# A change to a kernel

A Trainium2 kernel in Tile for eight cores. Each change is traced through the code before it is run; then its result is given, and at the end why.

## The inputs

From the reference program:

~~~python
D_MODEL = 1024
BATCH = 1
SEQ = 1024
DEPTH = 2
CHUNK = 64
Q_BLOCK = 128
HEAD_DIM = 64
ROPE_THETA = 10000.0
EPS = 1e-6
N_HEADS_TOTAL = D_MODEL // HEAD_DIM
SB_HEADS = N_HEADS_TOTAL // 4
SB_WIDTH = SB_HEADS * HEAD_DIM
SW_HEADS = N_HEADS_TOTAL // 2
SW_KV_HEADS = SW_HEADS // 4
SW_WINDOW = 128
SW_WINDOW_CHUNKS = SW_WINDOW // CHUNK
SW_WIDTH = SW_HEADS * HEAD_DIM
ML_HEADS = N_HEADS_TOTAL // 4
ML_NOPE = HEAD_DIM
ML_ROPE = HEAD_DIM // 2
ML_V = HEAD_DIM
ML_Q_RANK = D_MODEL // 4
ML_KV_RANK = D_MODEL // 8
ML_WIDTH = ML_HEADS * ML_V
MIX_WIDTH = SB_WIDTH + SW_WIDTH + ML_WIDTH
D_FF = 4 * D_MODEL
IN_SB = 3 * SB_WIDTH
IN_SW = SW_WIDTH + 2 * SW_KV_HEADS * HEAD_DIM
IN_ML = ML_Q_RANK + ML_KV_RANK + ML_ROPE
IN_WIDTH = IN_SB + IN_SW + IN_ML
kernel_name = "hybrid_stickbreak_swa_mla_block"
_drawn_inputs = setup_float32
def setup_float32(seed: int = 0) -> dict:
    key = jax.random.key(0)
    ks = jax.random.split(key, 16)
    def nrm(k, shape, scale):
        return jax.random.normal(k, shape, jnp.float32) * scale
    def gain(k, shape):
        return 1.0 + 0.02 * jax.random.normal(k, shape, jnp.float32)
    return {
        "x": nrm(ks[0], (BATCH, SEQ, D_MODEL), 1.0),
        "attn_norm": gain(ks[1], (DEPTH, D_MODEL)),
        "w_in": nrm(ks[2], (DEPTH, D_MODEL, IN_WIDTH), D_MODEL ** -0.5),
        "mla_q_norm": gain(ks[3], (DEPTH, ML_Q_RANK)),
        "mla_kv_norm": gain(ks[4], (DEPTH, ML_KV_RANK)),
        "w_mla_uq": nrm(ks[5], (DEPTH, ML_Q_RANK, ML_HEADS * (ML_NOPE + ML_ROPE)), ML_Q_RANK ** -0.5),
        "w_mla_ukv": nrm(ks[6], (DEPTH, ML_KV_RANK, ML_HEADS * (ML_NOPE + ML_V)), ML_KV_RANK ** -0.5),
        "sink_logits": nrm(ks[7], (DEPTH, SW_HEADS), 0.5),
        "group_norm": gain(ks[8], (DEPTH, MIX_WIDTH)),
        "w_out": nrm(ks[9], (DEPTH, MIX_WIDTH, D_MODEL), MIX_WIDTH ** -0.5),
        "mlp_norm": gain(ks[10], (DEPTH, D_MODEL)),
        "w_mlp_in": nrm(ks[11], (DEPTH, D_MODEL, D_FF), D_MODEL ** -0.5),
        "w_mlp_out": nrm(ks[12], (DEPTH, D_FF, D_MODEL), D_FF ** -0.5),
        "final_norm": gain(ks[13], (D_MODEL,)),
    }
def setup_float32(seed=0):
    import zlib
    import numpy as np
    out = dict(_drawn_inputs(seed))
    spreads = {}
    factors = {'mla_q_norm': 8.0,
     'mla_kv_norm': 4.655,
     'sink_logits': 8.0,
     'group_norm': 3.171,
     'mlp_norm': 3.036,
     'final_norm': 2.711}
    for name, (base, spread) in spreads.items():
        noise = np.random.default_rng([zlib.crc32(name.encode()), seed]).standard_normal(out[name].shape)
        drawn = base * np.exp(spread * noise) if base else spread * noise
        out[name] = __import__('jax').numpy.asarray(drawn.astype(out[name].dtype))
    for name, factor in factors.items():
        out[name] = (out[name] * factor).astype(out[name].dtype)
    return out
def setup_inputs():
    return {k: jnp.asarray(v).astype(jnp.bfloat16) for k, v in setup_float32(0).items()}
~~~

## The kernel

This version passes the check below. Parts that the changes do not touch are left out, as marked.

~~~python
import numpy as np
import ml_dtypes
import concourse.bass as bass
from concourse import mybir
BF = mybir.dt.bfloat16
F32 = mybir.dt.float32
HF = mybir.dt.float16
AF = mybir.ActivationFunctionType
OP = mybir.AluOpType
AX = mybir.AxisListType
EPS = 1e-6
ALL = ("core_a", "core_b", "hbm")
GROUPS = [list(range(8))]
NEG = -30000.0
# ... lines 15 to 22 left out
def _const_tables():
    i = np.arange(128)
    ident = np.eye(128)
# ... lines 26 to 35 left out
    perm128 = np.zeros((128, 128))
    perm128[:64, :64] = perm(64)
    perm128[64:, 64:] = perm(64)
    permml = np.zeros((128, 128))
# ... lines 40 to 42 left out
    for h in range(2):
# ... lines 44 to 49 left out
        ml = np.where(kc <= lim, 0.0, NEG)
        half.append(np.concatenate([sb, ml], axis=1))
# ... lines 52 to 62 left out
    rope = np.stack([csw, ssw, cml, sml], axis=1)
    rope = rope.reshape(128, 4, 8, 128).transpose(2, 0, 1, 3).reshape(8 * 128, 512)
    return common, half, rope
def kernel(tc, ins, outs):
    nc = tc.nc
    bf = ml_dtypes.bfloat16
    common_np, half_np, rope_np = _const_tables()
# ... lines 70 to 76 stand in the diff
        def bank(b, shape=(128, 512), dt=F32, name="bank"):
            return pp.tile(list(shape), dt, tag=f"b{b}", name=name)
        x_tok = ap.tile([128, 1024], BF, name="x_tok")
        nc.sync.dma_start(out=x_tok[:], in_=ins["x"][0])
        common = cp.tile([128, 10, 128], HF, name="common")
        nc.sync.dma_start(out=common[:], in_=common_d[:, :].rearrange("p (a b) -> p a b", b=128))
        ident = common[:, 0, :]
        negtri, negones = common[:, 1, :], common[:, 2, :]
        ones, o128, o256, o512, o1024 = (common[:, j, :] for j in range(3, 8))
        perm128, permml = common[:, 8, :], common[:, 9, :]
        exp_set = [S.preload_act_table_set("natural_log_exp_and_others")]
# ... lines 88 to 98 left out
        epst = cp.tile([128, 1], F32, name="epst")
        nc.vector.memset(epst[:], EPS)
        half = cp.tile([128, 320], HF, name="half")
        rope = cp.tile([128, 4, 128], F32, name="rope")
# ... lines 103 to 106 left out
        sbmask, mlmask = half[:, 0:64], half[:, 64:320]
        Wml, Wsb, Wsw, Wuq, Wukv, Wo, W1, W2 = [], [], [], [], [], [], [], []
        NS = mybir.DependencyInfo(mybir.DependencyClass.NoSync, mybir.DependencyReason.DATA)
        def after(a, b):
            tc.add_manual_dep(a.ins, b.ins.name, NS, reason="order")
        def act_exp(*a, **k):
            i = S.activation(*a, **k)
            after(i, exp_set[0])
            return i
# ... lines 116 to 148 left out
        def feed(src=None):
            if pending:
                for o, i in pending.pop(0):
                    load(o, i, src)
# ... lines 153 to 158 left out
        PIECES = [(0, 32), (32, 32), (64, 32), (96, 32)]
# ... lines 160 to 163 left out
        X = []
        for p, (c, n) in enumerate(PIECES):
            X.append(ap.tile([128, 8, n], F32, tag=f"x{p}", name=f"x{p}"))
# ... lines 167 to 169 left out
        gains = cp.tile([128, 64], F32, name="gains")
        V.tensor_copy(gains[:], gps[:])
        gO = cp.tile([64, L, 16], F32, name="gO")
        for q in range(2):
            V.tensor_copy(gO[:].rearrange("p l (k q) -> p q (l k)", q=2)[:, q], gains[64 * q:64 * q + 64, 32:48])
        sinkb = cp.tile([128, 2], F32, name="sinkb")
        sink8 = cp.tile([128, 2], F32, name="sink8")
        def load_sinks():
            sps = bank(5, (128, 2), F32, "sps")
# ... lines 179 to 188 stand in the diff
            view = lg[:, 0:n]
            if len(out.shape) == 3:
                view = view.rearrange("p (a b) -> p a b", b=128)
            act_exp(view, ms, AF.Ln, bias=epst[:])
            act_exp(out, view, AF.Exp, scale=-0.5)
        def a2a(pairs, stream, pattern="R p S f -> S p R f", rep=None):
            with tc.collective(replica_groups=GROUPS, shared_outs=[o for o, _ in pairs], sems=1, stream=stream) as cc:
                (recv,) = cc.sems
                inc = 0
                for o, i in pairs:
                    if rep:
                        inc += cc.remote_dma_broadcast_einops(o, i, remote_sem=recv, repeat=rep)
                    else:
                        inc += cc.remote_dma_broadcast_einops(o, i, remote_sem=recv, rearrange=pattern)
                cc.wait_inc(recv, inc, acquire=[o for o, _ in pairs])
        o1024b = cp.tile([128, 128], BF, name="o1024b")
        V.tensor_copy(o1024b[:], o1024)
        def scaled(src, col, n, name):
# ... lines 207 to 220 stand in the diff
            def __init__(self, l):
                self.l = l
                self.h = []
                self.s_ml = ap.tile([96, 8, 128], HF, tag="s_ml", name="s_ml")
                self.s_mlq = ap.tile([96, 8, 64], HF, tag="s_mlq", name="s_mlq")
                self.s_vml = ap.tile([128, 8, 64], HF, tag="s_vml", name="s_vml")
                self.s_sb = ap.tile([64, 8, 192], HF, tag="s_sb", name="s_sb")
                self.s_vsb = ap.tile([128, 8, 64], HF, tag="s_vsb", name="s_vsb")
                self.s_sw = ap.tile([64, 8, 256], HF, tag="s_sw", name="s_sw")
                self.s_vsw = ap.tile([128, 8, 64], HF, tag="s_vsw", name="s_vsw")
                self.swq = self.sbv = None
                self.lat = bank(6, (128, 4, 128), F32, "lat")
# ... lines 233 to 245 stand in the diff
                for m in range(3):
                    for k in range(8):
                        T.matmul(self.lat[:, m, c:c + n], Wml[l][:, k, 128 * m:128 * m + 128], hT[:, k, :], start=(k == 0), stop=(k == 7))
                for k in range(8):
                    T.matmul(self.lat[64:96, 3, c:c + n], Wml[l][:, k, 384:416], hT[:, k, :], start=(k == 0), stop=(k == 7))
                for m in range(4):
                    for k in range(8):
                        T.matmul(self.sbp[:, m, c:c + n], Wsb[l][:, k, 128 * m:128 * m + 128], hT[:, k, :], start=(k == 0), stop=(k == 7))
            def sv(self, i=-1):
                l = self.l
                if self.sbv is None:
                    self.sbv = bank(2, (128, 256), F32, "sbv")
                c, n, hT = self.h[i]
                for k in range(8):
                    T.matmul(self.sbv[c:c + n, :], hT[:, k, :], Wsb[l][:, k, 512:768], start=(k == 0), stop=(k == 7))
            def sw(self, i=-1):
# ... lines 262 to 265 left out
                c, n, hT = self.h[i]
# ... lines 267 to 273 left out
            def latents(self):
                l, lat = self.l, self.lat
                sql = tp.tile([128, 3, 128], BF, tag="sql", name="sql")
                S.activation(sql[:], lat[:, 0:3, :], AF.Square)
                self.kra = kra = tp.tile([96, 2, 128], HF, tag="kra", name="kra")
                V.tensor_tensor(kra[64:96, 0, :], lat[64:96, 3, :], rope[64:96, 2, :], OP.mult)
                V.tensor_tensor(kra[64:96, 1, :], lat[64:96, 3, :], rope[64:96, 3, :], OP.mult)
                lms = bank(5, (128, 2, 128), F32, "lms")
# ... lines 282 to 303 stand in the diff
                return r_sb, r_vsb
            def up(self):
                l, cT = self.l, self.cT
                qml = bank(3, (128, 4, 128), F32, "qml")
                for j in range(4):
                    for k in range(2):
                        T.matmul(qml[0:96, j, :], Wuq[l][:, k, 96 * j:96 * j + 96], cT[:, k, :], start=(k == 0), stop=(k == 1))
# ... lines 311 to 452 stand in the diff
                    T.matmul(oc[:, 64:128], r_vsw[:, r, :], ptw[i][:, r % 4, 64:128], start=True, stop=True, skip_group_check=True)
                    T.matmul(oc[:, 0:64], vwin[:, r, :], ptw[i][:, r % 4, 0:64], start=True, stop=True, skip_group_check=True)
                S.copy(o_sw[:, 4 * i:4 * i + 4, :], osw[0:64])
# ... lines 456 to 492 stand in the diff
                    nn = 64 * (8 - kk)
                    T.matmul(zv[kb][:, n - nn:n], negones, sp[:, kk, 512 - nn:512], start=False, stop=False, skip_group_check=True)
                T.matmul(zv[kb], negtri, sp[:, kb, 512 - n:512], start=False, stop=True, skip_group_check=True)
                return act_exp(wt[:, kb, 512 - n:512], zv[kb], AF.Exp, scale=0.125)
            sqo = ap.tile([64, 16, 128], BF, tag="s_sw", name="sqo")
            rg = tp.tile([128, 3, 128], HF, tag="rg", name="rg")
# ... lines 499 to 518 stand in the diff
                    for m in range(8):
# ... lines 520 to 538 stand in the diff
                T.matmul(osb[0:64, 512 - n:512], r_vsb[:, kb, :], wt[:, kb, 512 - n:512], start=(kb == 0), stop=(kb == 7), skip_group_check=True)
# ... lines 540 to 556 stand in the diff
                T.matmul(oml[0:64, c:512], r_vml[:, kb, :], pt[:, kb, c:512], start=(kb == 0), stop=(kb == 7), skip_group_check=True)
# ... lines 558 to 565 stand in the diff
                xg.append(ap.tile([128, 8, n], BF, tag=f"xg{p}", name=f"xg{p}"))
                hx.append(hxa[:, p])
                V.tensor_tensor(xg[p][:], wps[p // 2][:, :, c % 64:c % 64 + n], X[p][:], OP.add)
# ... lines 569 to 578 stand in the diff
            def mlp_norm():
                sq = tp.tile([128, 8, 128], BF, tag="sq", name="sq_mlp")
                for p, (c, n) in enumerate(PIECES):
                    S.activation(sq[:, :, c:c + n], x1[p][:], AF.Square)
# ... lines 583 to 588 left out
            def mlp_in(p):
                c, n = PIECES[p]
                nt = 8 * n
                hm = ap.tile([128, 4, nt], BF, tag=f"hm{p % 2}", name="hm")
                for m in range(4):
                    hp = bank(m % 2, name="hp")
                    for k in range(8):
                        T.matmul(hp[:, 0:nt].rearrange("p (r f) -> p r f", f=n), W1[l][:, k, 128 * m:128 * m + 128], hx[p][:, :, k, :], start=(k == 0), stop=(k == 7))
                    rl = tp2.tile([128, 512], BF, tag="rl", name="rl")
                    S.activation(rl[:, 0:nt], hp[:, 0:nt], AF.Relu)
                    h_i = V.tensor_tensor(hm[:, m, :], rl[:, 0:nt], rl[:, 0:nt], OP.mult)
# ... lines 600 to 606 stand in the diff
                yr = yra[:, p]
                for m2 in range(4):
                    yp = bank(2 + m2 % 2, name="yp")
                    for mm in range(2):
                        m = 2 * m2 + mm
                        for k in range(4):
                            T.matmul(yp[:, mm * nt:mm * nt + nt], W2[l][:, k, 128 * m:128 * m + 128], hm[:, k, :], start=(k == 0), stop=(k == 3))
                    dst = ys[:, :, 2 * m2:2 * m2 + 2, :].rearrange("p r m f -> p m r f")
                    src = yp[:, 0:2 * nt].rearrange("p (m r f) -> p m r f", m=2, f=n)
                    if m2 % 2:
# ... lines 617 to 622 stand in the diff
                red = bank(4, name="red")
                for r in range(8):
                    T.matmul(red[:, 0:8 * n], identb[:], yra[:, p, r, :], start=(r == 0), stop=(r == 7))
                dl = tp2.tile([128, 8, n], F32, tag="pe", name="dl")
                V.tensor_tensor(dl[:], red[:, 0:8 * n].rearrange("p (m f) -> p m f", f=n), r2[:, c:c + n].unsqueeze(1).to_broadcast([128, 8, n]), OP.mult)
                X[p] = ap.tile([128, 8, n], F32, tag=f"x{p}", name=f"x{p}")
                return V.tensor_tensor(X[p][:], dl[:], x1[p][:], OP.add)
            if l + 1 == L:
                oall = wp.tile([128, 8, 1024], BF, tag="wo", name="oall")
# ... lines 632 to 638 stand in the diff
                for k in range(8):
                    T.transpose(ops[0:n, k, :], oT[:, k, :], identb[:])
                ofin = ap.tile([128, 1024], BF, tag=f"ofin{p % 2}", name="ofin")
                S.copy(ofin[c:c + n, 0:512], ops[0:n, 0:4].rearrange("p k f -> p (k f)"))
                V.tensor_copy(ofin[c:c + n, 512:1024], ops[0:n, 4:8].rearrange("p k f -> p (k f)"))
                a2a([(oall[c:c + n], ofin[c:c + n, :])], f"ag{p}", rep="R p f -> S p R f")
                nc.sync.dma_start(out=outs[0][0].rearrange("(r p) d -> p r d", p=128)[c:c + n], in_=oall[c:c + n])
            last = l + 1 == L
            hm = mlp_in(0)
            mlp_out(0, hm)
            mlp_norm()
            hm = mlp_in(1)
            mlp_out(1, hm)
            hm = mlp_in(2)
            reduce_piece(0)
            if last:
                final_piece(0)
            mlp_out(2, hm)
            hm = mlp_in(3)
# ... lines 658 to 680 stand in the diff
~~~

## The check

Each version is built for the chip and then run in the instruction-level simulator with its race detector on. The run must end, and the outputs must be finite and agree with the reference within bounds. A version can fail by a data race, a semaphore race, a deadlock, NaN or inf, wrong values, a read of memory that it has not written, or a refusal by the build. The simulator fills memory that was never written with NaN and refuses most reads of bytes that still belong to an earlier tile. Tile gives a tile its slot at its first write; tiles of one tag take their slots in the order in which the code first writes them, while other ready work may be reordered; a deadlock over slots is found when the kernel is built.

## Change 1, to the kernel above

~~~diff
--- before.py
+++ after.py
@@ -70,7 +70,19 @@
     common_d = nc.inline_tensor(common_np.astype(np.float16), name="k_common")
     half_d = nc.inline_tensor(half_np.astype(np.float16), name="k_half")
     rope_d = nc.inline_tensor(rope_np.astype(np.float32), name="k_rope")
-    V, S, T, G = nc.vector, nc.scalar, nc.tensor, nc.gpsimd
+    pinned = [False]
+    class Ordered:
+        def __init__(self, eng):
+            self.eng = eng
+        def __getattr__(self, name):
+            fn = getattr(self.eng, name)
+            def call(*a, **k):
+                i = fn(*a, **k)
+                if pinned[0]:
+                    tc.keep_in_program_order(i)
+                return i
+            return call
+    V, S, T, G = Ordered(nc.vector), Ordered(nc.scalar), Ordered(nc.tensor), nc.gpsimd
     with tc.sbuf_pool(name="const", bufs=1) as cp, tc.sbuf_pool(name="wts", bufs=1) as wp, \
             tc.sbuf_pool(name="act", bufs=1) as ap, tc.sbuf_pool(name="tmp", bufs=1) as tp, tc.sbuf_pool(name="tmp2", bufs=2) as tp2, \
             tc.psum_pool(name="ps", bufs=1) as pp:
@@ -179,10 +191,9 @@
             T.matmul(sps[:], ones[0:1, :], sink1[:], start=True, stop=True)
             V.tensor_copy(sinkb[:], sps[:])
             V.tensor_scalar(sink8[:], sps[:], 8.0, None, OP.mult)
-        pin = tc.keep_in_program_order
         def fold_w1(l):
             for k in range(8):
-                pin(V.tensor_scalar(W1[l][:, k, :], W1[l][:, k, :], gains[:, 16 + 8 * l + k:17 + 8 * l + k], None, OP.mult))
+                tc.keep_in_program_order(nc.vector.tensor_scalar(W1[l][:, k, :], W1[l][:, k, :], gains[:, 16 + 8 * l + k:17 + 8 * l + k], None, OP.mult))
         def rsqrt_eps(out, ms):
             n = int(np.prod(out.shape[1:]))
             lg = tp.tile([128, 256], F32, tag="lg", name="lg")
@@ -207,14 +218,17 @@
             t = tp2.tile([128, 8, n], F32, tag="xgn", name=name)
             V.tensor_tensor(t[:], src, gains[:, col:col + 8].unsqueeze(2).to_broadcast([128, 8, n]), OP.mult)
             return t
-        def piece_rstd(x, p, n, b, name):
-            sq = tp2.tile([128, 8, n], BF, tag="sqp", name="sqp_" + name)
-            S.activation(sq[:], x[:], AF.Square)
-            ps = bank(b, (128, 128), F32, "ms_" + name)
+        def joint_rstd(ps, b, name):
+            c, n = PIECES[ps[0]][0], sum(PIECES[p][1] for p in ps)
+            sq = tp2.tile([128, 8, n], BF, tag=f"sqp{n}", name="sqp_" + name)
+            for p in ps:
+                o = PIECES[p][0] - c
+                S.activation(sq[:, :, o:o + PIECES[p][1]], X[p][:], AF.Square)
+            ps_ = bank(b, (128, 128), F32, "ms_" + name)
             for k in range(8):
-                T.matmul(ps[:, 0:n], o1024, sq[:, k, :], start=(k == 0), stop=(k == 7))
-            rs = tp2.tile([128, 2, n], F32, tag="rs", name="rs_" + name)
-            act_exp(rs[:, 0, :], ps[:, 0:n], AF.Ln, bias=epst[:])
+                T.matmul(ps_[:, 0:n], o1024, sq[:, k, :], start=(k == 0), stop=(k == 7))
+            rs = tp2.tile([128, 2, n], F32, tag=f"rs{n}", name="rs_" + name)
+            act_exp(rs[:, 0, :], ps_[:, 0:n], AF.Ln, bias=epst[:])
             act_exp(rs[:, 1, :], rs[:, 0, :], AF.Exp, scale=-0.5)
             return rs[:, 1, :]
         class Proj:
@@ -233,13 +247,13 @@
                 self.sbp = bank(7, (128, 4, 128), F32, "sbp")
             def norm(self, ps):
                 c, n = PIECES[ps[0]][0], sum(PIECES[p][1] for p in ps)
-                hT = ap.tile([128, 8, n], HF, tag=f"hT{ps[0]}_{n}", name=f"hT{ps[0]}")
+                hT = ap.tile([128, 8, n], HF, tag=f"hT{ps[0]}", name=f"hT{ps[0]}")
                 self.h.append((c, n, hT))
-                for p in ps:
-                    pc, pn = PIECES[p]
-                    xs = scaled(X[p][:], 8 * self.l, pn, "xs")
-                    r = piece_rstd(X[p], p, pn, 5, "attn")
-                    V.tensor_tensor(hT[:, :, pc - c:pc - c + pn], xs[:], r.unsqueeze(1).to_broadcast([128, 8, pn]), OP.mult)
+                xs = [scaled(X[p][:], 8 * self.l, PIECES[p][1], "xs") for p in ps]
+                r = joint_rstd(ps, 5, "attn")
+                for p, x in zip(ps, xs):
+                    o, pn = PIECES[p][0] - c, PIECES[p][1]
+                    V.tensor_tensor(hT[:, :, o:o + pn], x[:], r[:, o:o + pn].unsqueeze(1).to_broadcast([128, 8, pn]), OP.mult)
             def qk(self, i=-1):
                 l = self.l
                 c, n, hT = self.h[i]
@@ -282,22 +296,28 @@
                 T.matmul(lms[:, 0, :], o256, sql[:, 0, :], start=True, stop=False)
                 T.matmul(lms[:, 0, :], o256, sql[:, 1, :], start=False, stop=True)
                 T.matmul(lms[:, 1, :], o128, sql[:, 2, :], start=True, stop=True)
-                lr = tp.tile([128, 2, 128], F32, tag="lr", name="lr")
-                rsqrt_eps(lr[:], lms[:])
+                self.lms = lms
+            def lat_norm(self):
+                self.lr = tp.tile([128, 2, 128], F32, tag="lr", name="lr")
+                rsqrt_eps(self.lr[:], self.lms[:])
+            def lat_out(self):
+                l, lat = self.l, self.lat
                 self.cT = cT = tp.tile([128, 3, 128], HF, tag="cT", name="cT")
                 for m, gc, li in ((0, 48 + 2 * l, 0), (1, 49 + 2 * l, 0), (2, 52 + l, 1)):
-                    V.scalar_tensor_tensor(cT[:, m, :], lat[:, m, :], gains[:, gc:gc + 1], lr[:, li, :], OP.mult, OP.mult)
-            def send_sb(self):
-                sbp, sbv = self.sbp, self.sbv
+                    V.scalar_tensor_tensor(cT[:, m, :], lat[:, m, :], gains[:, gc:gc + 1], self.lr[:, li, :], OP.mult, OP.mult)
+            def evac_sb(self):
+                sbp = self.sbp
                 sview = self.s_sb[:].rearrange("p (t q h) f -> p t q h f", t=2, q=2)
                 for par in range(2):
                     r0 = 64 * par
                     S.copy(sview[:, :, par, :, 128:192], sbp[r0:r0 + 64, 0:2, :].rearrange("p t (h f) -> p t h f", h=2))
-                    for hh in range(2):
-                        V.tensor_copy(sview[:, :, par, hh, 0:128], sbp[r0:r0 + 64, 2:4, :])
+                    V.tensor_copy(sview[:, :, par, 0, 0:128], sbp[r0:r0 + 64, 2:4, :])
+                kview = self.s_sb[:].rearrange("p (j h) f -> p j h f", h=2)
+                V.tensor_copy(kview[:, :, 1, 0:128], kview[:, :, 0, 0:128])
+            def send_sb(self):
                 vv = self.s_vsb[:].rearrange("p (j h) f -> p j h f", h=2)
-                for hh in range(2):
-                    S.copy(vv[:, :, hh, :], sbv[:].rearrange("p (j f) -> p j f", f=64))
+                S.copy(vv[:, :, 0, :], self.sbv[:].rearrange("p (j f) -> p j f", f=64))
+                V.tensor_copy(vv[:, :, 1, :], vv[:, :, 0, :])
                 r_sb = ap.tile([64, 8, 192], HF, tag="r_sb", name="r_sb")
                 r_vsb = ap.tile([128, 8, 64], HF, tag="r_vsb", name="r_vsb")
                 a2a([(r_sb[:], self.s_sb[:]), (r_vsb[:], self.s_vsb[:])], "sb")
@@ -311,142 +331,172 @@
                 kml = bank(4, (128, 4, 128), F32, "kml")
                 for j in range(4):
                     T.matmul(kml[0:64, j, :], Wukv[l][:, 128 * j:128 * j + 64], cT[:, 2, :], start=True, stop=True)
-                vml = bank(5, (128, 256), F32, "vml")
+                vml = bank(2, (128, 256), F32, "vml")
                 T.matmul(vml[:].rearrange("p (j f) -> p j f", f=64), cT[:, 2, :], Wukv[l][:].rearrange("p (j f) -> p j f", f=128)[:, :, 64:128], start=True, stop=True)
-                self.qml, self.kml, self.vml = qml, kml, vml
-            def send_ml(self):
-                qml, kml, vml, kra = self.qml, self.kml, self.vml, self.kra
-                s_ml, s_mlq, s_vml = self.s_ml, self.s_mlq, self.s_vml
-                qa = tp.tile([96, 4, 128], HF, tag="qa", name="qa")
-                qb = tp.tile([96, 4, 128], HF, tag="qb", name="qb")
-                V.tensor_tensor(qb[64:96], qml[64:96], rope[64:96, 3:4, :].to_broadcast([32, 4, 128]), OP.mult)
-                V.tensor_tensor(qa[:], qml[0:96], rope[0:96, 2:3, :].to_broadcast([96, 4, 128]), OP.mult)
-                vv = s_vml[:].rearrange("p (j h) f -> p j h f", h=2)
-                for hh in range(2):
-                    S.copy(vv[:, :, hh, :], vml[:].rearrange("p (j f) -> p j f", f=64))
                 krp = bank(5, (128, 128), F32, "krp")
-                T.matmul(krp[64:96], ident[64:96, 64:96], kra[64:96, 0, :], start=True, stop=False)
-                T.matmul(krp[64:96], permml[64:96, 64:96], kra[64:96, 1, :], start=False, stop=True)
-                qrp = bank(3, (128, 4, 128), F32, "qrp")
-                T.matmul(qrp[0:96], ident[0:96, 0:96], qa[:], start=True, stop=False)
-                T.matmul(qrp[0:96], permml[64:96, 0:96], qb[64:96], start=False, stop=True)
-                mview = s_ml[:].rearrange("p (j h) f -> p j h f", h=2)
-                for hh in range(2):
-                    V.tensor_copy(mview[0:64, :, hh, 0:128], kml[0:64])
-                S.copy(s_ml[64:96, :, 0:128], krp[64:96].unsqueeze(1).to_broadcast([32, 8, 128]))
-                S.copy(s_mlq[:].rearrange("p (j h) f -> p j h f", h=2), qrp[0:96].rearrange("p j (h f) -> p j h f", h=2))
-                r_ml = ap.tile([96, 8, 128], HF, tag="r_ml", name="r_ml")
-                r_mlq = ap.tile([96, 8, 64], HF, tag="r_mlq", name="r_mlq")
-                r_vml = ap.tile([128, 8, 64], HF, tag="r_vml", name="r_vml")
-                a2a([(r_ml[:], s_ml[:]), (r_mlq[:], s_mlq[:]), (r_vml[:], s_vml[:])], "ml")
-                return r_ml, r_mlq, r_vml
-            def send_sw(self):
-                swq, swkv, s_sw, s_vsw = self.swq, self.swkv, self.s_sw, self.s_vsw
-                wa = tp.tile([128, 5, 128], HF, tag="wa", name="wa")
-                wb = tp.tile([128, 5, 128], HF, tag="wb", name="wb")
+                T.matmul(krp[64:96], ident[64:96, 64:96], self.kra[64:96, 0, :], start=True, stop=False)
+                T.matmul(krp[64:96], permml[64:96, 64:96], self.kra[64:96, 1, :], start=False, stop=True)
+                self.qml, self.kml, self.vml, self.krp = qml, kml, vml, krp
+            def sw_rope(self):
+                swq, swkv = self.swq, self.swkv
+                self.wa = wa = tp.tile([128, 5, 128], HF, tag="wa", name="wa")
+                self.wb = wb = tp.tile([128, 5, 128], HF, tag="wb", name="wb")
                 for dst, ti in ((wa, 0), (wb, 1)):
                     V.tensor_tensor(dst[:, 0:4, :], swq[:], rope[:, ti:ti + 1, :].to_broadcast([128, 4, 128]), OP.mult)
                 for dst, ti in ((wa, 0), (wb, 1)):
                     V.tensor_tensor(dst[:, 4, :], swkv[:, 0, :], rope[:, ti, :], OP.mult)
+            def sw_rot(self):
+                wa, wb, s_sw, s_vsw = self.wa, self.wb, self.s_sw, self.s_vsw
                 wview = s_sw[:].rearrange("p (t q) f -> p t q f", q=2)
-                for g in range(2):
-                    S.copy(s_vsw[:, 4 * g:4 * g + 4, :], swkv[:, 1, 64 * g:64 * g + 64].unsqueeze(1).to_broadcast([128, 4, 64]))
-                qrots = [bank(b, (128, 4, 128), F32, "qrot") for b in (7, 6)]
+                for par, b in ((0, 7), (1, 6)):
+                    c0 = 64 * par
+                    qrot = bank(b, (128, 4, 128), F32, "qrot")
+                    T.matmul(qrot[0:64], ident[:, c0:c0 + 64], wa[:, 0:4, :], start=True, stop=False)
+                    T.matmul(qrot[0:64], perm128[:, c0:c0 + 64], wb[:, 0:4, :], start=False, stop=True)
+                    S.copy(wview[:, :, par, 0:128], qrot[0:64])
                 krot = bank(0, (128, 2, 128), F32, "krot")
-                for par in range(2):
-                    c0 = 64 * par
-                    T.matmul(qrots[par][0:64], ident[:, c0:c0 + 64], wa[:, 0:4, :], start=True, stop=False)
-                    T.matmul(qrots[par][0:64], perm128[:, c0:c0 + 64], wb[:, 0:4, :], start=False, stop=True)
-                    S.copy(wview[:, :, par, 0:128], qrots[par][0:64])
                 for par in range(2):
                     c0 = 64 * par
                     T.matmul(krot[0:64, par, :], ident[:, c0:c0 + 64], wa[:, 4, :], start=True, stop=False)
                     T.matmul(krot[0:64, par, :], perm128[:, c0:c0 + 64], wb[:, 4, :], start=False, stop=True)
-                for g in range(2):
-                    V.tensor_copy(s_sw[:, 4 * g:4 * g + 4, 128:256], krot[0:64, g:g + 1, :].to_broadcast([64, 4, 128]))
+                gv = s_sw[:].rearrange("p (g i) f -> p g i f", g=2)
+                V.tensor_copy(gv[:, :, 0, 128:256], krot[0:64, 0:2, :])
+                V.tensor_copy(gv[:, :, 1:4, 128:256], gv[:, :, 0:1, 128:256].to_broadcast([64, 2, 3, 128]))
+            def sw_v(self):
+                gv = self.s_vsw[:].rearrange("p (g i) f -> p g i f", g=2)
+                S.copy(gv[:, :, 0, :], self.swkv[:, 1, :].rearrange("p (g f) -> p g f", g=2))
+                V.tensor_copy(gv[:, :, 1:4, :], gv[:, :, 0:1, :].to_broadcast([128, 2, 3, 64]))
+            def send_sw(self):
                 r_sw = ap.tile([64, 8, 256], HF, tag="r_sw", name="r_sw")
                 r_vsw = ap.tile([128, 8, 64], HF, tag="r_vsw", name="r_vsw")
-                a2a([(r_sw[:], s_sw[:]), (r_vsw[:], s_vsw[:])], "sw")
+                a2a([(r_sw[:], self.s_sw[:]), (r_vsw[:], self.s_vsw[:])], "sw")
                 return r_sw, r_vsw
+            def ml_rope(self):
+                qml = self.qml
+                self.qa = qa = tp.tile([96, 4, 128], HF, tag="qa", name="qa")
+                self.qb = qb = tp.tile([96, 4, 128], HF, tag="qb", name="qb")
+                V.tensor_tensor(qb[64:96], qml[64:96], rope[64:96, 3:4, :].to_broadcast([32, 4, 128]), OP.mult)
+                V.tensor_tensor(qa[:], qml[0:96], rope[0:96, 2:3, :].to_broadcast([96, 4, 128]), OP.mult)
+            def ml_k(self):
+                s_ml, s_vml = self.s_ml, self.s_vml
+                S.copy(s_ml[64:96, 0, 0:128], self.krp[64:96])
+                mview = s_ml[:].rearrange("p (j h) f -> p j h f", h=2)
+                V.tensor_copy(mview[0:64, :, 0, 0:128], self.kml[0:64])
+                V.tensor_copy(mview[0:64, :, 1, 0:128], mview[0:64, :, 0, 0:128])
+                V.tensor_copy(s_ml[64:96, 1:8, :], s_ml[64:96, 0:1, :].to_broadcast([32, 7, 128]))
+            def ml_v(self):
+                vv = self.s_vml[:].rearrange("p (j h) f -> p j h f", h=2)
+                S.copy(vv[:, :, 0, :], self.vml[:].rearrange("p (j f) -> p j f", f=64))
+                V.tensor_copy(vv[:, :, 1, :], vv[:, :, 0, :])
+            def ml_rot(self):
+                qrp = bank(3, (128, 4, 128), F32, "qrp")
+                T.matmul(qrp[0:96], ident[0:96, 0:96], self.qa[:], start=True, stop=False)
+                T.matmul(qrp[0:96], permml[64:96, 0:96], self.qb[64:96], start=False, stop=True)
+                S.copy(self.s_mlq[:].rearrange("p (j h) f -> p j h f", h=2), qrp[0:96].rearrange("p j (h f) -> p j h f", h=2))
+            def send_ml(self):
+                r_ml = ap.tile([96, 8, 128], HF, tag="r_ml", name="r_ml")
+                r_mlq = ap.tile([96, 8, 64], HF, tag="r_mlq", name="r_mlq")
+                r_vml = ap.tile([128, 8, 64], HF, tag="r_vml", name="r_vml")
+                a2a([(r_ml[:], self.s_ml[:]), (r_mlq[:], self.s_mlq[:]), (r_vml[:], self.s_vml[:])], "ml")
+                return r_ml, r_mlq, r_vml
+        def table(name, behind):
+            pre = S.preload_act_table_set(name)
+            for i in behind:
+                after(pre, i)
+            return pre
+        pinned[0] = True
         pr = Proj(0)
-        for ps in ((0, 1), (2, 3)):
-            pr.norm(ps)
-            pr.qk()
+        pr.norm((0, 1))
+        pr.norm((2, 3))
+        pr.qk(0)
+        pr.qk(1)
+        pr.sv(0)
         for l in range(L):
+            pr.latents()
+            pr.sv()
+            pr.evac_sb()
+            pr.lat_norm()
             if l == 0:
-                pr.sv(0)
-                pr.sv(1)
-                pr.latents()
-                r_sb, r_vsb = pr.send_sb()
                 pr.sw(0)
-                pr.sw(1)
-            else:
-                pr.sv()
-                pr.latents()
-                r_sb, r_vsb = pr.send_sb()
-                pr.sw()
-            pr.up()
+            r_sb, r_vsb = pr.send_sb()
+            pr.sw()
+            pr.lat_out()
+            pr.sw_rope()
             if l == 0:
                 load_sinks()
-            r_sw, r_vsw = pr.send_sw()
-            r_ml, r_mlq, r_vml = pr.send_ml()
+            pr.up()
+            pr.sw_v()
+            pr.ml_rope()
             pending.extend(chunks_out(l))
             rO = ap.tile([64, 16, 128], HF, tag="rO", name="rO")
             offs = [(0, 0), (1, 0), (2, 0), (3, 0), (4, 0), (3, 320), (2, 384), (1, 448)]
-            zb = [bank(i, name=f"z{i}") for i in range(5)]
-            zv = [zb[b_][:, o_:o_ + 64 * (8 - kb)] for kb, (b_, o_) in enumerate(offs)]
-            for kb in (1, 7, 2, 6, 3, 5, 4, 0):
-                z = zv[kb]
-                T.matmul(z.rearrange("p (r f) -> p r f", f=64), r_sb[:, kb, 0:128], r_sb[:, kb:8, 128:192], start=(kb < 5), stop=False, skip_group_check=True)
-                T.matmul(z[:, 0:64], ident, sbmask, start=False, stop=True, skip_group_check=True)
+            zb, zv = {}, {}
+            def sb_scores(kbs):
+                for kb in kbs:
+                    b_, o_ = offs[kb]
+                    if b_ not in zb:
+                        zb[b_] = bank(b_, name=f"z{b_}")
+                    zv[kb] = z = zb[b_][:, o_:o_ + 64 * (8 - kb)]
+                    T.matmul(z.rearrange("p (r f) -> p r f", f=64), r_sb[:, kb, 0:128], r_sb[:, kb:8, 128:192], start=(kb < 5), stop=False, skip_group_check=True)
+                    T.matmul(z[:, 0:64], ident, sbmask, start=False, stop=True, skip_group_check=True)
             spw = ap.tile([128, 2, 8, 512], HF, tag="ys", name="spw")
             sp, wt = spw[:, 0], spw[:, 1]
+            def softplus(kbs):
+                for kb in kbs:
+                    n = 64 * (8 - kb)
+                    i = S.activation(sp[:, kb, 512 - n:512], zv[kb], AF.Softplus, scale=0.125)
+                    after(i, exp_set[0])
+                    sps_i.append(i)
             sps_i = []
-            for kb in (7, 6, 5, 4, 3, 2, 1, 0):
-                n = 64 * (8 - kb)
-                sps_i.append(S.activation(sp[:, kb, 512 - n:512], zv[kb], AF.Softplus, scale=0.125))
-            pre = S.preload_act_table_set("natural_log_exp_and_others")
-            for i_ in sps_i:
-                after(i_, exp_set[0])
-                after(pre, i_)
-            exp_set[0] = pre
+            pr.sw_rot()
+            r_sw, r_vsw = pr.send_sw()
+            pr.ml_k()
+            pr.ml_v()
+            pr.ml_rot()
+            r_ml, r_mlq, r_vml = pr.send_ml()
+            sb_scores((1, 7, 2, 6, 3, 5, 4, 0))
+            softplus((7, 6, 5, 4, 3, 2, 1, 0))
+            exp_set[0] = table("natural_log_exp_and_others", sps_i)
             for i_ in (0, 3, 5, 7):
                 feed(sps_i[i_])
             vwin = tp.tile([128, 8, 64], HF, tag="vwin", name="vwin")
             G.memset(vwin[64:128, 0, :], 0.0)
             G.tensor_copy(vwin[0:64, :, :], r_vsw[0:64, :, :])
             G.tensor_copy(vwin[64:128, 1:8, :], r_vsw[64:128, 0:7, :])
-            smx = [tp.tile([128, 4], F32, tag=f"smx{i}", name="smx") for i in range(2)]
+            smx = [tp.tile([128, 2, 4], F32, tag=f"smx{i}", name="smx") for i in range(2)]
             ssum = [tp.tile([128, 3, 4], F32, tag=f"ssum{i}", name="ssum") for i in range(2)]
-            sub = [tp.tile([128, 4, 128], F32, tag=f"sub{i}", name="sub") for i in range(2)]
             pwn = [tp.tile([128, 4, 128], HF, tag=f"pwn{i}", name="pwn") for i in range(2)]
             ptw = [tp.tile([128, 4, 128], HF, tag=f"ptw{i}", name="ptw") for i in range(2)]
             o_sw = ap.tile([64, 8, 128], HF, tag="o_sw", name="o_sw")
+            swb = [None, None]
             def sw_scores(i):
-                swb = bank(6 + i, (128, 4, 128), F32, f"sw{i}")
+                swb[i] = bank(6 + i, (128, 4, 128), F32, f"sw{i}")
                 for r in range(4 * i, 4 * i + 4):
-                    sc = swb[:, r % 4, :]
+                    sc = swb[i][:, r % 4, :]
                     T.matmul(sc[64:128, :], r_sw[:, r, 64:128], r_sw[:, r, 128:256], start=True, stop=True, skip_group_check=True)
                     T.matmul(sc[0:64, 0:64], r_sw[:, r, 0:64], r_sw[:, r, 128:192], start=True, stop=True, skip_group_check=True)
                     if r > 0:
                         T.matmul(sc[0:64, 64:128], r_sw[:, r, 0:64], r_sw[:, r - 1, 192:256], start=True, stop=True, skip_group_check=True)
                     else:
                         V.memset(sc[0:64, 64:128], NEG)
-                V.reduce_max(smx[i][:], swb[:], axis=AX.X)
-                V.tensor_scalar(smx[i][:], smx[i][:], sink8[:, l:l + 1], None, OP.max)
-                V.tensor_tensor(sub[i][:], swb[:], smx[i][:].unsqueeze(2).to_broadcast([128, 4, 128]), OP.subtract)
+            def sw_max(i):
+                V.reduce_max(smx[i][:, 0], swb[i][:], axis=AX.X)
+                V.tensor_scalar(smx[i][:, 1], smx[i][:, 0], sink8[:, l:l + 1], -0.125, OP.max, OP.mult)
             def sw_exp(i):
-                act_exp(sub[i][:], sub[i][:], AF.Exp, scale=0.125)
-                act_exp(ssum[i][:, 1], smx[i][:], AF.Exp, bias=sinkb[:, l:l + 1], scale=-0.125)
-                V.reduce_sum(ssum[i][:, 0], sub[i][:], axis=AX.X)
+                for r in range(4):
+                    act_exp(pwn[i][:, r, :], swb[i][:, r, :], AF.Exp, bias=smx[i][:, 1, r:r + 1], scale=0.125, accum_out=ssum[i][:, 0, r:r + 1])
+                act_exp(ssum[i][:, 1], smx[i][:, 1], AF.Exp, bias=sinkb[:, l:l + 1])
+            def sw_norm(i):
                 V.tensor_tensor(ssum[i][:, 0], ssum[i][:, 0], ssum[i][:, 1], OP.add)
                 V.reciprocal(ssum[i][:, 2], ssum[i][:, 0])
-                V.tensor_tensor(pwn[i][:], sub[i][:], ssum[i][:, 2].unsqueeze(2).to_broadcast([128, 4, 128]), OP.mult)
-            def sw_out(i):
+                for r in range(4):
+                    V.tensor_scalar(pwn[i][:, r, :], pwn[i][:, r, :], ssum[i][:, 2, r:r + 1], None, OP.mult)
+            def sw_tr(i):
                 twb = bank(6 + i, (128, 4, 128), HF, "twb")
                 for r in range(4):
                     T.transpose(twb[:, r, :], pwn[i][:, r, :], ident)
                 V.tensor_copy(ptw[i][:], twb[:])
+            def sw_pv(i):
                 osw = bank(6 + i, (128, 4, 128), F32, f"osw{i}")
                 for r in range(4 * i, 4 * i + 4):
                     oc = osw[0:64, r % 4, :]
@@ -456,37 +506,48 @@
             pt = ap.tile([128, 8, 512], HF, tag="hm", name="pt")
             msc = 96.0 ** -0.5
             SBANK = ((5,), (3,), (2, 1), (0, 4))
+            stt = {}
             def ml_scores(i):
                 ncol = 256 * (i + 1)
                 halves = [(c, min(512, ncol - c)) for c in range(0, ncol, 512)]
                 sbk = [bank(b, name=f"s{i}") for b in SBANK[i]]
-                mx = tp2.tile([128, 4], F32, tag="mx", name="mx")
                 for hi, (c, n) in enumerate(halves):
                     last = c + n == ncol
                     T.matmul(sbk[hi][:, 0:n].rearrange("p (b f) -> p b f", f=128), r_mlq[:, 2 * i:2 * i + 2, :].rearrange("p r f -> p (r f)"), r_ml[:, c // 128:(c + n) // 128, 0:128], start=True, stop=not last, skip_group_check=True)
                     if last:
                         T.matmul(sbk[hi][:, n - 256:n], ident, mlmask, start=False, stop=True, skip_group_check=True)
+                stt[i] = [ncol, halves, sbk]
+            def ml_max(i):
+                ncol, halves, sbk = stt[i]
+                mx = tp2.tile([128, 4], F32, tag=f"mx{i}", name="mx")
+                for hi, (c, n) in enumerate(halves):
                     V.reduce_max(mx[:, hi:hi + 1], sbk[hi][:, 0:n], axis=AX.X)
                 if len(halves) == 2:
-                    V.tensor_tensor(mx[:, 0:1], mx[:, 0:1], mx[:, 1:2], OP.max)
-                V.tensor_scalar(mx[:, 2:3], mx[:, 0:1], -msc, None, OP.mult)
-                return ncol, halves, sbk, mx
-            def ml_probs(i, st):
-                ncol, halves, sbk, mx = st
+                    V.tensor_scalar(mx[:, 2:3], mx[:, 0:1], mx[:, 1:2], -msc, OP.max, OP.mult)
+                else:
+                    V.tensor_scalar(mx[:, 2:3], mx[:, 0:1], -msc, None, OP.mult)
+                stt[i].append(mx)
+            def ml_exp(i):
+                ncol, halves, sbk, mx = stt[i]
                 pe = tp2.tile([128, 1024], HF, tag="pe", name="pe")
-                sm = tp2.tile([128, 4], F32, tag="sm", name="sm")
+                sm = tp2.tile([128, 4], F32, tag=f"sm{i}", name="sm")
                 for hi, (c, n) in enumerate(halves):
                     e = act_exp(pe[:, c:c + n], sbk[hi][:, 0:n], AF.Exp, bias=mx[:, 2:3], scale=msc, accum_out=sm[:, hi:hi + 1])
+                stt[i] += [pe, sm]
+                return e
+            def ml_norm(i):
+                ncol, halves, sbk, mx, pe, sm = stt[i]
                 if len(halves) == 2:
                     V.tensor_tensor(sm[:, 0:1], sm[:, 0:1], sm[:, 1:2], OP.add)
                 V.reciprocal(sm[:, 2:3], sm[:, 0:1])
                 V.tensor_scalar(pe[:, 0:ncol], pe[:, 0:ncol], sm[:, 2:3], None, OP.mult)
+            def ml_tr(i):
+                ncol, halves, sbk, mx, pe, sm = stt[i]
                 tb = bank(SBANK[i][0], (128, 8, 128), HF, "tb")
                 nb = ncol // 128
                 for kb in range(nb):
                     T.transpose(tb[:, kb, :], pe[:, 128 * kb:128 * kb + 128], ident)
                 V.tensor_copy(pt[:, 0:nb, 128 * i:128 * i + 128], tb[:, 0:nb, :])
-                return e
             def sb_weights(kb):
                 n = 64 * (8 - kb)
                 for kk in range(7, kb, -1):
@@ -499,20 +560,27 @@
             oN = ap.tile([128, 8, 128], HF, tag="oN", name="oN")
             rOg = ap.tile([64, 16, 128], HF, tag="rOg", name="rOg")
             wps = []
-            def group_out(g):
-                a, b, mat = ((0, 4, o256), (4, 12, o512), (12, 16, o256))[g]
-                gms = bank(5, (128, 128), F32, "gms")
+            GR = ((0, 4, o256), (4, 12, o512), (12, 16, o256))
+            gmsb = {}
+            def go_sq(g):
+                a, b, mat = GR[g]
+                gms = gmsb[g] = bank(5, (128, 128), F32, "gms")
                 G.tensor_tensor(rOg[:, a:b, :], rO[:, a:b, :], gO[:, l, a:b].unsqueeze(2).to_broadcast([64, b - a, 128]), OP.mult)
                 mid = (a + b) // 2
                 S.activation(sqo[:, a:mid, :], rO[:, a:mid, :], AF.Square)
                 V.tensor_tensor(sqo[:, mid:b, :], rO[:, mid:b, :], rO[:, mid:b, :], OP.mult)
                 for j in range(a, b):
                     T.matmul(gms[:], mat[0:64, :], sqo[:, j, :], start=(j == a), stop=(j == b - 1))
-                rsqrt_eps(rg[:, g, :], gms[:])
+            def go_rs(g):
+                rsqrt_eps(rg[:, g, :], gmsb[g][:])
+            def go_n(g):
+                a, b, mat = GR[g]
                 src = rOg[:, a:b, :].rearrange("p (k q) f -> p k q f", q=2)
                 nk = (b - a) // 2
                 for par in range(2):
                     V.tensor_tensor(oN[64 * par:64 * par + 64, a // 2:b // 2, :], src[:, :, par, :], rg[0:64, g:g + 1, :].to_broadcast([64, nk, 128]), OP.mult)
+            def go_mm(g):
+                a, b, mat = GR[g]
                 if not wps:
                     wps.extend(bank(6 + i, (128, 8, 64), F32, f"wps{i}") for i in range(2))
                 for h in range(2):
@@ -520,19 +588,36 @@
                         for k in range(a // 2, b // 2):
                             T.matmul(wps[h][:, m, :], Wo[l][:, k, 128 * m:128 * m + 128], oN[:, k, 64 * h:64 * h + 64], start=(k == 0 and m == 0), stop=(k == 7), skip_group_check=True)
             sw_scores(0)
+            sw_max(0)
             sw_scores(1)
-            st0 = ml_scores(0)
-            for kb in (7, 6, 5, 4):
-                e = sb_weights(kb)
+            sw_max(1)
+            e = sb_weights(7)
+            sb_weights(6)
+            sb_weights(5)
+            sw_exp(0)
+            e = sb_weights(4)
             feed(e)
-            sw_exp(0)
-            for kb in (3, 2):
-                e = sb_weights(kb)
+            sw_norm(0)
+            ml_scores(0)
+            ml_max(0)
+            sw_exp(1)
+            sb_weights(3)
+            sw_tr(0)
+            sw_norm(1)
+            e = sb_weights(2)
             feed(e)
-            sw_exp(1)
-            for kb in (1, 0):
-                sb_weights(kb)
-            sw_out(0)
+            sw_pv(0)
+            sw_tr(1)
+            sb_weights(1)
+            ml_scores(1)
+            ml_max(1)
+            sb_weights(0)
+            sw_pv(1)
+            a2a([(rO[:, 4:12, :], o_sw[:])], "osw")
+            ml_scores(2)
+            ml_max(2)
+            ml_exp(0)
+            ml_exp(1)
             osb = bank(4, name="osb")
             for kb in range(8):
                 n = 64 * (8 - kb)
@@ -540,17 +625,23 @@
             o_sb = ap.tile([64, 8, 64], HF, tag="o_sb", name="o_sb")
             S.copy(o_sb[:], osb[0:64, :].rearrange("p (r f) -> p r f", f=64))
             a2a([(rO[:, 0:4, :].rearrange("p j (h f) -> p (j h) f", h=2), o_sb[:])], "osb")
-            sw_out(1)
-            a2a([(rO[:, 4:12, :], o_sw[:])], "osw")
-            st1 = ml_scores(1)
-            st2 = ml_scores(2)
-            ml_probs(0, st0)
-            ml_probs(1, st1)
-            st3 = ml_scores(3)
-            feed(ml_probs(2, st2))
-            feed(ml_probs(3, st3))
-            group_out(0)
-            group_out(1)
+            ml_scores(3)
+            ml_norm(0)
+            ml_tr(0)
+            ml_max(3)
+            feed(ml_exp(2))
+            ml_norm(1)
+            ml_tr(1)
+            feed(ml_exp(3))
+            ml_norm(2)
+            ml_tr(2)
+            go_sq(0)
+            ml_norm(3)
+            ml_tr(3)
+            go_rs(0)
+            go_sq(1)
+            go_n(0)
+            go_rs(1)
             oml = bank(1, name="oml")
             for kb in range(8):
                 c = 128 * (kb // 2)
@@ -558,8 +649,14 @@
             o_ml = ap.tile([64, 8, 64], HF, tag="o_ml", name="o_ml")
             S.copy(o_ml[:], oml[0:64, :].rearrange("p (r f) -> p r f", f=64))
             a2a([(rO[:, 12:16, :].rearrange("p j (h f) -> p (j h) f", h=2), o_ml[:])], "oml")
+            go_mm(0)
+            go_n(1)
+            go_mm(1)
             fold_w1(l)
-            group_out(2)
+            go_sq(2)
+            go_rs(2)
+            go_n(2)
+            go_mm(2)
             x1, hx, xg = [], [], []
             hxa = ap.tile([128, 4, 8, 8, 32], BF, tag="ys", name="hxa")
             for p, (c, n) in enumerate(PIECES):
@@ -569,10 +666,12 @@
                 a2a([(hx[p], xg[p][:])], f"ag{p}", rep="R p k f -> S p R k f")
             for p, (c, n) in enumerate(PIECES):
                 x1.append(ap.tile([128, 8, n], F32, tag=f"x1{p}", name=f"x1{p}"))
+                pinned[0] = True
                 V.tensor_tensor(x1[p][:], wps[p // 2][:, :, c % 64:c % 64 + n], X[p][:], OP.add)
             if l + 1 < L:
                 alloc_in()
                 pending.extend(chunks_in(l + 1))
+            pinned[0] = False
             yra = ap.tile([128, 4, 8, 256], BF, tag="yra", name="yra")
             ysa = ap.tile([128, 2, 8, 8, 32], BF, tag="hm", name="ysa")
             r2 = ap.tile([128, 128], F32, tag="r2", name="r2")
@@ -600,7 +699,7 @@
                     if m % 2 == 0:
                         feed(h_i)
                 return hm
-            def mlp_out(p, hm):
+            def mlp_out(p, hm, mid=None):
                 c, n = PIECES[p]
                 nt = 8 * n
                 ys = ysa[:, p % 2]
@@ -617,6 +716,8 @@
                         V.tensor_copy(dst, src)
                     else:
                         S.copy(dst, src)
+                    if mid and m2 == 1:
+                        mid()
                 a2a([(yr, ys.rearrange("p r m f -> p r (m f)"))], f"rs{p}")
             def reduce_piece(p):
                 c, n = PIECES[p]
@@ -632,7 +733,7 @@
             def final_piece(p):
                 c, n = PIECES[p]
                 xs = scaled(X[p][:], 56, n, "xf")
-                r = piece_rstd(X[p], p, n, 5, "fin")
+                r = joint_rstd((p,), 5, "fin")
                 oT = ap.tile([128, 8, n], BF, tag=f"oT{p % 2}", name="oT")
                 V.tensor_tensor(oT[:], xs[:], r.unsqueeze(1).to_broadcast([128, 8, n]), OP.mult)
                 ops = bank(6 + p % 2, (128, 8, 128), BF, "ops")
@@ -658,23 +759,21 @@
             reduce_piece(1)
             if last:
                 final_piece(1)
-                mlp_out(3, hm)
-                reduce_piece(2)
-                final_piece(2)
+                def mid():
+                    reduce_piece(2)
+                    final_piece(2)
+                pinned[0] = True
+                mlp_out(3, hm, mid)
                 reduce_piece(3)
                 final_piece(3)
             else:
                 pr = Proj(l + 1)
                 pr.norm((0, 1))
-                mlp_out(3, hm)
-                pr.qk()
-                reduce_piece(2)
-                pr.norm((2,))
+                pinned[0] = True
+                mlp_out(3, hm, lambda: reduce_piece(2))
+                pr.qk(0)
                 pr.sv(0)
                 pr.sw(0)
                 reduce_piece(3)
-                pr.qk(1)
-                pr.norm((3,))
-                pr.sv(1)
-                pr.sw(1)
+                pr.norm((2, 3))
                 pr.qk()
~~~

### Trace

1. Hunks in order.
 - Prologue: `Ordered` wraps V, S and T. With `pinned[0]` set, each returned instruction goes to `tc.keep_in_program_order`.
 - `fold_w1` calls `nc.vector` and pins directly.
 - `piece_rstd` becomes `joint_rstd`, with tags `sqp{n}` and `rs{n}` and bank `b`.
 - `norm` handles two pieces together, with tags `hT0` and `hT2`.
 - `latents` is split into `lat_norm` and `lat_out`; `send_sb`, `send_sw` and `send_ml` are split; the head duplicates become SBUF copies. `vml` moves from bank 5 to bank 2.
 - Score bank allocation moves into `sb_scores`.
 - Window softmax: `smx` gains a row, `sub` is gone, `accum_out` fills `ssum`.
 - MLA helpers are split around `stt`, and `group_out` is split around `gmsb`.
 - The main sequence is reordered, with `osw` before `osb`.
 - `mlp_out` takes a `mid` callback; the layer 1 projection is regrouped.

2. The main suspicion: with one slot per bank tag and pinned queues, does any tile's first write precede, in code, a reader of the tile before it? Projection banks, layer 0:
 - Bank 5: two `ms_attn`, each read by the Ln before the next; `lms`, read in `lat_norm`; `sps`, read in `load_sinks`; `krp`, written in `up`.
 - Bank 2: `sbv` is last read by `S.copy(vv[:, :, 0, :], self.sbv...` in `send_sb`, and `vml` is written later in `up`.
 - Bank 7: `sbp` is read in `evac_sb`, then `qrot`.
 - Bank 6: `lat` is read in `latents` and `lat_out`, then `qrot`.
 - Bank 3: `qml` is read in `ml_rope`, then `qrp`. Bank 4: `kml` is read in `ml_k`.

 The banks of `swq` and `swkv` are in left-out lines. `swq` is read in `sw_rope` and `swkv` last in `sw_v`, both before `krot` takes bank 0 and before the z tiles. No cycle appears on the printed lines.

3. Attention banks, in pinned order. `sb_scores` writes banks 1, 2, 3, 4 and 0 after `ml_k`, `ml_v`, the `qrp` copy and the `krot` copy, so their holders are released.
 - `ml_scores(0)` takes bank 5 after `krp` was read in `ml_k`.
 - `ml_scores(1)` takes bank 3, which held z3 and z5; `sb_weights(5)` and `sb_weights(3)` precede it.
 - `ml_scores(2)` takes banks 2 and 1, held by z2, z6, z1 and z7; all four exponentials precede it.
 - `osb` takes bank 4 after `sb_weights(4)`. `ml_scores(3)` takes banks 0 and 4 after `sb_weights(0)` and after the `S.copy` of `osb`.
 - `tb` reuses banks 5, 3, 2 and 0, each after its `ml_exp(i)`. `oml` takes bank 1 after `ml_exp(2)`.
 - Bank 5 then runs `tb(0)`, gms 0, gms 1, gms 2; `go_rs(0)` precedes `go_sq(1)` and `go_rs(1)` precedes `go_sq(2)`.
 - Banks 6 and 7: scores, `twb`, `osw`, `wps`. `sw_exp(i)` precedes `sw_tr(i)`, whose copy precedes `sw_pv(i)`, and both `osw` copies precede `go_mm(0)`.

4. Do the two `pe` slots stall? `ml_exp(0)` and `ml_exp(1)` take both. `ml_exp(2)` follows `ml_norm(0)` and `ml_tr(0)`; `ml_exp(3)` follows `ml_norm(1)` and `ml_tr(1)`. The `xgn` pair holds exactly the two `xs` of one `norm`, both consumed by the hT multiplies before the next `norm`.

5. Shared SBUF tags. `sqo` takes tag `s_sw` in `go_sq(0)`, after `send_sw`. `hxa` takes `ys` after `spw` was last read for `osb`. `ysa` takes `hm` after `pt` was read for `oml`. All agree with code order.

6. Are the new copies fed by written bytes?
 - `evac_sb`: `s_sb` has 8 rows indexed as t, q, h. The h=0 rows are written for par 0 and 1 at j = 2t+q; then `kview[:, :, 1, 0:128]` copies [64, 4, 128] from h=0. Columns 128:192 get both h rows from the S copy.
 - `ml_k`: slot 0 of partitions 64:96 comes from `krp`, then slots 1 to 7 are broadcast as [32, 7, 128]. Partitions 0:64 get h=0, then h=1.
 - `sw_rot`: `krot` g=0 and g=1 go to rows 0 and 4, broadcast to 1–3 and 5–7 as [64, 2, 3, 128]. `sw_v` has the same form on 128 partitions.

 Source and destination rows are disjoint, so the overlap hazard that the Trainium skill's VectorE page gives for 2-port modes does not arise.

7. Window softmax values. Row 1 of `smx` is max(m, 8·sink)·(-0.125). The probability is exp(0.125·s + row 1); the sink term is exp(row 1 + sink). Both match the old subtraction form. `accum_out` fills `ssum[:, 0, r]` for r = 0 to 3, and row 1 is written before `sw_norm` adds. `accum_out` columns are fp32 and `pwn` is at most 1 in fp16. The bias is a [128,1] operand, which ACTIVATE accepts.

8. MLA state. `stt[i]` has 3 entries, 4 after `ml_max`, 6 after `ml_exp`; each unpack matches its place, since `ml_max(3)` precedes `ml_exp(3)`. With two halves, `mx[:, 2]` is max(mx0, mx1)·(-msc). `pt` columns for i cover nb = 2(i+1) blocks, which is what `c = 128 * (kb // 2)` reads.

9. `joint_rstd`: for (2, 3), c = 64, n = 64, and offsets 0 and 32 fill `sq` before the matmuls. r[:, 0:32] and r[:, 32:64] go to the two pieces. For a final piece, n = 32 fills the whole tile.

10. Coverage of projections. Layer 0: qk 0 and 1, `sv(0)`, `sv()`, `sw(0)` under `l == 0`, then `sw()`. Layer 1: qk(0), sv(0) and sw(0) before `reduce_piece(3)`, then `norm((2, 3))`, qk(), and in the loop sv() and sw(). Index -1 is the second pair each time. Nothing is skipped or doubled.

11. The callback: after m2 = 1, `reduce_piece(2)` waits on the rs2 exchange, which every core issued in `mlp_out(2)`. It uses bank 4 while yp uses 2 and 3. In the last layer `final_piece(2)` uses banks 5 and 6, free after `wps` became `x1`. Could a core wait for rs3 before sending it? `reduce_piece(3)` follows the whole of `mlp_out(3)`, so it cannot.

12. Collectives: `osw` now precedes `osb` on all cores alike, on separate streams and disjoint parts of `rO`. `go_sq(0)` reads rows 0:4 and `go_sq(1)` rows 4:12, after the respective `a2a` in code. `a2a` itself is untouched.

13. Activation sets: softplus follows `exp_set[0]`, the new preload follows all eight, and later exponentials depend on it. Feeds before the fold number eight, as before.

14. SBUF: `sub` frees 4096 bytes and the hT tags 1024; `sqp64` adds 2048, `rs64` adds 1024, small tags a few hundred. The total falls.

15. Weighing: every wait found points backwards in code order, so pinning closes no visible cycle. Operands are written before they are read. The riskiest new access is `vml` in bank 2 under the pinned tensor queue, closed by the `S.copy` from `self.sbv` in `send_sb`. The residual risk lies in the unseen banks of `sw` and in the builder's handling of pins. The forecast is a pass.

Verdict before the run: it passes the check (chance of passing: 83 in 100).

### Result

The version passed the check.

## Why change 1 passed

A near version deadlocked:

~~~text
concourse.bass_interp.DeadlockException: Deadlock detected!
Tile vwin_2009 (needed by I-2010, InstMemset from kernel.py::463) is waiting for a slot of tag 'vwin' (without tag= or offset=, a tile's tag is its name) of pool 'tmp' (bufs=1); all of that tag's slots are held by vwin_623.
Tile sps_531 (needed by I-532, InstMatmult from kernel.py::80) is waiting for a slot of tag 'b5' of pool 'ps' (bufs=1); all of that tag's slots are held by krp_528.
If the tiles on a line above must be live at the same time, raise bufs= for their tag or give some of them another tag.
[cut]
~~~

From that version to this one:

~~~diff
--- before.py
+++ after.py
@@ -423,7 +423,7 @@
             pr.lat_out()
             pr.sw_rope()
-            pr.up()
             if l == 0:
                 load_sinks()
+            pr.up()
             pr.sw_v()
             pr.ml_rope()
~~~

Every bank tag has one slot (`bufs=1`), and the version holds because under `Ordered` the pinned order never places a tile's first write before a reader of that bank's previous tile. Once pinned, T, V and S each keep code order.

The tightest place is bank 5 in layer 0. `lms` is read in `lat_norm`. `load_sinks` then writes `sps`, and the two vector reads into `sinkb` and `sink8` follow at once. Only afterwards does `pr.up()` write `krp`, which is held until `S.copy(s_ml[64:96, 0, 0:128], self.krp[64:96])` in `ml_k`. The line that keeps this right is `load_sinks()` standing ahead of `pr.up()`.

The near version swaps them. Its message says that `sps_531`, needed by the matmul I-532, waits for a slot of tag 'b5' held by `krp_528`. The message does not print the rest of the cycle, but it follows from the code. The `krp` copy on S stands behind the `qrot` copies of `sw_rot`, the `qrot` matmuls on T stand behind the `sps` matmul, and that matmul waits for `krp`. The `vwin_2009` line is likely a consequence: layer 1's unpinned `G.memset` waits for layer 0's stuck `vwin_623`.

The rule on first writes and slots comes from the check's text, and the pinning from the code. The build stops, so nothing reaches a chip.

The trace in hindsight. The forecast was right. Step 2 decided it: it asked whether a tile's first write precedes a reader of the tile before it, and listed bank 5 as `lms`, `sps`, `krp` in that order. It did not trace the cycle that the opposite order closes.

Step 11 is false in "banks 5 and 6, free after `wps` became `x1`". `wps` lies in banks 6 and 7, never in bank 5, and on the printed lines later holders are `ms_fin` of `final_piece(0)` and `final_piece(1)` in bank 5, and `ops` of `final_piece(0)` in bank 6; all are read before `final_piece(2)`.

Step 15 named `vml` in bank 2 as the riskiest access. That is a judgement and not shown false, but the near version broke elsewhere, on `krp` and `sps` in bank 5.

The banks of `swq` and `swkv` rested on left-out lines; the pass settles that they close no slot cycle.

To carry over. When engine queues are pinned to code order and a PSUM tag has one slot, list that bank's tiles in code order and check that every reader of one tile stands before the next tile's first write. If it does not, follow the queues of both engines for a cycle, as with `krp` and `sps` here.
